# A change to a kernel

A Trainium2 kernel in raw Bass. Each change is traced through the code before it is run; then its result is given, and at the end why.

## The inputs

From the reference program:

~~~python
D_MODEL = 1024
BATCH = 1
SEQ = 512
DEPTH = 2
CHUNK = 64
Q_BLOCK = 128
N_MIXERS = 3
EPS = 1e-6
RET_HEADS = 4
RET_DK = D_MODEL
RET_DV = 2 * D_MODEL
RET_HK = RET_DK // RET_HEADS
RET_HV = RET_DV // RET_HEADS
RET_IN = 2 * RET_DK + 2 * RET_DV
ROPE_BASE = 10000.0
FOX_HEADS = 16
FOX_HD = 64
FOX_W = FOX_HEADS * FOX_HD
FOX_IN = 4 * FOX_W + FOX_HEADS
FOX_FORGET_BIAS = 2.0
GLA_HEADS = 4
GLA_DK = D_MODEL // 2
GLA_DV = D_MODEL
GLA_HK = GLA_DK // GLA_HEADS
GLA_HV = GLA_DV // GLA_HEADS
GLA_RANK = 16
GLA_TAU = 16.0
GLA_IN = 2 * GLA_DK + 2 * GLA_DV + GLA_RANK
MAX_POS_OFFSET = 100000
DEPTH_2 = 1
SB_HEADS = 8
SB_HEAD_DIM = 128
SB_WIDTH = SB_HEADS * SB_HEAD_DIM
SB_BLOCK = 128
GDN_HEADS = 8
GDN_HEAD_DIM = 128
GDN_WIDTH = GDN_HEADS * GDN_HEAD_DIM
GDN_CONV = 4
GDN_CHUNK = 64
PEER_HEADS = 8
PEER_N_KEYS = 128
PEER_N_EXPERTS = PEER_N_KEYS * PEER_N_KEYS
PEER_D_KEY = 256
PEER_HALF = PEER_D_KEY // 2
PEER_TOPK = 16
PEER_TOKEN_BLOCK = 128
def setup_inputs(seed=0):
    out = dict(first_inputs(seed))
    for name, value in second_inputs(seed + 1).items():
        if name != "x":
            out[name + "_2"] = value
    return out
def setup_inputs(seed=0):
    import zlib
    import numpy as np
    out = dict(_drawn_inputs(seed))
    spreads = {}
    factors = {'norm_g': 3.372,
     'fox_b_f': 2.947,
     'fox_q_gain': 8.0,
     'fox_k_gain': 8.0,
     'final_g': 3.359,
     'mix_norm_w_2': 3.047,
     'sb_q_norm_w_2': 26.807,
     'sb_k_norm_w_2': 26.07,
     'gdn_out_norm_w_2': 17.558,
     'ffn_norm_w_2': 26.44}
    for name, (base, spread) in spreads.items():
        noise = np.random.default_rng([zlib.crc32(name.encode()), seed]).standard_normal(out[name].shape)
        drawn = base * np.exp(spread * noise) if base else spread * noise
        out[name] = __import__('jax').numpy.asarray(drawn.astype(out[name].dtype))
    for name, factor in factors.items():
        out[name] = (out[name] * factor).astype(out[name].dtype)
    return out
~~~

## The kernel

This version passes the check below. Parts that the changes do not touch are left out, as marked.

~~~python
import math
from contextlib import ExitStack, contextmanager
import numpy as np
import concourse.bass as bass
import concourse.mybir as mybir
F32 = mybir.dt.float32
F32R = mybir.dt.float32r
BF16 = mybir.dt.bfloat16
I32 = mybir.dt.int32
U32 = mybir.dt.uint32
ALU = mybir.AluOpType
ACT = mybir.ActivationFunctionType
AX = mybir.AxisListType.X
P = 128
S = 512
D = 1024
TT = S // P
KT = D // P
CW = 512
KH = KT // 2
EPS = 1e-6
RET_HEADS, RET_HK, RET_HV, RET_DV = 4, 256, 512, 2048
FOX_HEADS, FOX_HD = 16, 64
SB_HEADS, SB_HD = 8, 128
GDN_HEADS, GDN_HD, CONV = 8, 128, 4
PEER_HEADS, PEER_KEYS, TOPK = 8, 128, 16
NEG = -1.0e30
JOIN_PIECES = 128
JOIN_ROWS = PEER_KEYS * PEER_KEYS * 2 // JOIN_PIECES
C_IDENT = 0
C_ONES = 128
C_HALF = 256
C_LE = 384
C_LT = 512
C_GT = 640
C_DIAG = 768
C_INV = 896
C_IOTA = 897
C_SEL = 913
C_WIDTH = C_SEL + FOX_HEADS * P
def shape_constants():
    r = np.arange(P)
    c = np.zeros((P, C_WIDTH), np.float32)
    c[:, C_IDENT:C_IDENT + P] = np.eye(P)
    c[:, C_ONES:C_ONES + P] = 1.0
    c[:, C_HALF:C_HALF + P] = (r[:, None] // 64) == (r[None] // 64)
    c[:, C_LE:C_LE + P] = r[:, None] <= r[None]
    c[:, C_LT:C_LT + P] = r[:, None] < r[None]
    c[:, C_GT:C_GT + P] = r[:, None] > r[None]
    c[:, C_DIAG:C_DIAG + P] = np.where(r[None] <= r[:, None], 0.0, NEG)
    c[:, C_INV] = np.float32(10000.0) ** (-np.arange(P, dtype=np.float32) / np.float32(P))
    c[:, C_IOTA:C_IOTA + TOPK] = np.arange(TOPK)
# ... lines 53 to 75 left out
        self.engine, self.sem, self.n, self.base = engine, sem, 0, 0
# ... lines 77 to 89 left out
def build(nc, a, out):
# ... lines 91 to 101 left out
    def sbuf(stack, name, shape, dt=F32, side=None):
        return stack.enter_context(nc.sbuf_tensor(name, shape, dt, side=side))
    raw = [sbuf(ctx, f"weights_raw{h}", [P, KH, CW], side="right") for h in range(2)]
    split_tiles = ctx.enter_context(ExitStack())
    whi = [sbuf(split_tiles, f"weights_high{h}", [P, KH, CW], F32R, side="right") for h in range(2)]
    wlo = [sbuf(split_tiles, f"weights_low{h}", [P, KH, CW], F32R, side="right") for h in range(2)]
# ... lines 108 to 113 left out
    pb = ctx.enter_context(nc.psum_tensor("proj_banks", [P, 4, CW], F32))
# ... lines 115 to 134 left out
    def load(sp, src, c, g, join=True):
        for h in range(2):
            sp.wait_ge(w_split[h], g + 1)
            sp.dma_start(raw[h][:, :, :], src(c, h)).then_inc(w_loaded[h], 16)
            if join:
                join_rows(sp)
    def load_chunks(sp, src, n, then=None):
        g0 = state["g"]
        for c in range(1, n):
            load(sp, src, c, g0 + c)
# ... lines 145 to 160 left out
    def stream(engine, split, n, *segments, ends=False):
        done = 0
        for first, count, body, *linked in list(segments) + [(n, 0, None)]:
            for lo, number, work, link in ((done, first - done, None, ()), (first, count, body, linked)):
# ... lines 165 to 168 left out
                with (link[0].loop(number // 2, link[1]) if link else rounds(engine, number // 2 - peel)) as i:
                    for slot in range(2):
                        split_second(split, lo + slot, i)
                        split_next(split, lo + slot, i)
                        if work is not None:
                            work(i, slot)
                if peel:
                    for slot in range(2):
                        split_second(split, n - 2 + slot)
                        if slot == 0:
                            split_next(split, n - 2)
                        if work is not None:
                            work(number // 2 - 1, slot)
            done = first + count
    def per_tile(engine, first, read):
        g0 = state["g"] + first
        def body(i, slot):
            for t in range(4):
                engine.wait_ge(tile_full[t], i * 2 + (g0 + slot + 2))
                read(i, slot, t).then_inc(tile_free[t], 1)
# ... lines 189 to 195 left out
    def project(pe, first, n, feature_major, act, split_k=False, ready=None):
        g0 = state["g"] + first
        a_hi, a_lo = act
        with rounds(pe, n // 2) as i:
            for slot in range(2):
                opens, closes = not (split_k and slot == 1), not (split_k and slot == 0)
                for h in range(2):
                    pe.wait_ge(w_split[h], i * 2 + (g0 + slot + 2))
                    for t in range(4):
                        if h == 0 and opens:
                            pe.wait_ge(tile_free[t], i * 2 + (g0 + slot + 1))
                        ts = slice(t * P, (t + 1) * P)
                        for k in range(KH):
                            kk = h * KH + k + (KT if split_k and slot else 0)
# ... lines 210 to 218 left out
                            last.then_inc(first_used, 1)
    def project_half(pe, c, h, act, feature_major=True, tiles=range(4), ready=None):
        g = state["g"] + c
        a_hi, a_lo = act
        pe.wait_ge(w_split[h], g + 2)
        for t in tiles:
            if h == 0:
                pe.wait_ge(tile_free[t], g + 1)
            ts = slice(t * P, (t + 1) * P)
            for k in range(KH):
                kk = h * KH + k
                if ready is not None and t == 0:
                    pe.wait_ge(ready, kk + 1)
                w_cols, a_cols = (ts, slice(0, S)) if feature_major else (slice(0, CW), ts)
                last = passes(pb[:, t, :], whi[h][:, k, w_cols], wlo[h][:, k, w_cols], a_hi[:, kk, a_cols],
                              a_lo[:, kk, a_cols], feature_major, h == 0 and k == 0, h == 1 and k == KH - 1)
            if h == 1:
                last.then_inc(tile_full[t], 1)
            elif t == 3:
                last.then_inc(first_used, 1)
    def stage_end(n):
# ... lines 240 to 246 stand in the diff
            self.src, self.parts, self.n = src, parts, n
            self.hi_ready, self.ready = sem(tag + "in_high_ready"), sem(tag + "in_ready")
        def high(self, tiles):
            for k in tiles:
                nc.scalar.copy(self.parts[0][:, k, :], self.src[:, k, :]).then_inc(self.hi_ready, 1)
        def low(self, tiles):
            for k in tiles:
                nc.vector.wait_ge(self.hi_ready, k + 1)
                nc.vector.tensor_tensor(self.parts[1][:, k, :], self.src[:, k, :],
# ... lines 256 to 262 stand in the diff
                                                            sem(tag + "on_y_ready"), sem(tag + "on_squares"),
                                                            sem(tag + "on_y_squares"))
        e_ready, root_done, first_root_done, diag_ready = (sem(tag + "on_e_ready"), sem(tag + "on_root"),
                                                           sem(tag + "on_first_root"), sem(tag + "on_diag_ready"))
        ht_full, ht_read, low_ready = sem(tag + "on_ht_full"), sem(tag + "on_ht_read"), sem(tag + "on_low_ready")
        shift_full, shift_ready = sem(tag + "on_shift_full"), sem(tag + "on_shift_ready")
        z, gain, trash, gy, dg, ss = work
        tiles = 2 * KT if split_k else KT
# ... lines 271 to 277 stand in the diff
            def half_of(half):
                return slice(half * CW, (half + 1) * CW)
            with nc.Block() as block:
                @block.sync
                def _(sp):
                    if x_from is not None:
                        sp.dma_start(x[:, :, :], x_from).then_inc(x_loaded, 16)
                    load(sp, w_src, 1, g0 + 1)
                    sp.wait_ge(inp.ready, tiles)
                    sp.dma_start(gain[:, :], gain_row.partition_broadcast(P)).then_inc(g_loaded, 16)
                    if first is not None:
                        sp.dma_start(first[1][:, :], first[0].partition_broadcast(P)).then_inc(f_loaded, 16)
                    for c in range(2, n):
                        load(sp, w_src, c, g0 + c)
                    load(sp, then, 0, g0 + n)
                @block.tensor
                def _(pe):
                    def half_product(c, h, of):
                        opens, closes = not (split_k and c % 2), not (split_k and c % 2 == 0)
                        pe.wait_ge(w_split[h], g0 + c + 2)
                        for t in of:
                            if h == 0 and opens:
                                pe.wait_ge(tile_free[t], g0 + c + 1)
                            for k in range(KH):
                                kk = h * KH + k + (KT if split_k and c % 2 else 0)
                                if t == 0:
                                    pe.wait_ge(inp.ready, kk + 1)
                                cols = slice(t * P, (t + 1) * P)
                                last = passes(pb[:, t, :], whi[h][:, k, :], wlo[h][:, k, :], inp.parts[0][:, kk, cols],
                                              inp.parts[1][:, kk, cols], False, opens and h == 0 and k == 0,
# ... lines 308 to 324 left out
                    if modulated:
                        for f in range(KT):
                            last = nc.tensor.matmul(pa[:, 0, f:f + 1], gate[0:1, f * P:(f + 1) * P], ones[0:1, 0:1],
# ... lines 328 to 341 left out
                def _(act):
                    def square(t):
                        act.wait_ge(tile_free[t], stored(1))
                        act.wait_ge(inp.ready, tiles)
                        if t:
                            act.wait_ge(sq_done, t)
                            if first is not None:
# ... lines 349 to 351 left out
                        if first is None:
# ... lines 353 to 358 left out
                        nc.scalar.activation(trash[:, :], first[2][:, t, :], ACT.Square, accum_out=ss[:, 1, t:t + 1]
# ... lines 360 to 379 left out
                    inp.high(range(KH))
                    for c in range(n):
                        split_second(high, c)
                        if c == 0:
                            inp.high(range(KH, tiles))
# ... lines 385 to 395 left out
                def _(dve):
                    link = Steps(dve, step)
                    def store(c, t):
# ... lines 399 to 401 left out
                        if gate is None:
                            nc.vector.tensor_tensor(x[:, t, cols], pb[:, t, :], x[:, t, cols], ALU.add
                                                    ).then_inc(tile_free[t], per_half)
                            return
                        link(nc.vector.tensor_tensor(gy[:, t % 2, :], pb[:, t, :],
                                                     gate[:, 2 * D + half * CW:2 * D + (half + 1) * CW], ALU.mult))
                        nc.vector.tensor_tensor(x[:, t, cols], x[:, t, cols], gy[:, t % 2, :], ALU.add
                                                ).then_inc(tile_free[t], per_half)
                    def offset(t):
                        if first is not None:
                            dve.wait_ge(sq_done, t + 1)
                            nc.vector.tensor_scalar(ss[:, 2, t:t + 1], ss[:, 0, t:t + 1], EPS / D, EPS * EPS,
                                                    ALU.mult, ALU.add).then_inc(e_ready, 1)
                    def scales(t):
                        dve.wait_ge(root_done, t + 1)
                        root = ss[:, 5, t:t + 1] if first is not None else roots[:, t:t + 1]
                        link(nc.vector.reciprocal(root, ss[:, 3, t:t + 1]))
                        nc.vector.tensor_scalar_mul(dg[:, t, :], ident, root).then_inc(diag_ready, 1)
                        if first is not None:
                            dve.wait_ge(first_root_done, t + 1)
                            link(nc.vector.reciprocal(roots[:, t:t + 1], ss[:, 4, t:t + 1]))
                    def keep_low(m):
                        dve.wait_ge(ht_read, m + 1)
                        if modulated:
                            for f in range(4):
                                k, cols = 4 * (m % 2) + f, slice(m // 2 * P, (m // 2 + 1) * P)
                                last = nc.vector.scalar_tensor_tensor(
                                    into[1][:, k, cols], pa[:, m % 4, f * P:(f + 1) * P], shift[:, k:k + 1],
                                    into[0][:, k, cols].bitcast(F32), ALU.add, ALU.subtract)
# ... lines 431 to 435 left out
                    inp.low(range(KH))
                    if x_from is not None:
                        dve.wait_ge(x_loaded, 16)
                    for c in range(n):
                        split_second(low, c)
                        if c == 0:
                            inp.low(range(KH, tiles))
                        split_next(low, c)
                        if c == 0:
                            dve.wait_ge(inp.ready, tiles)
                            dve.wait_ge(g_loaded, 16)
                            if modulated:
                                dve.wait_ge(shift_full, 1)
                                nc.vector.tensor_copy(shift, pa[:, 0, 0:KT]).then_inc(shift_ready, 1)
                                nc.vector.scalar_tensor_tensor(gain[:, :], gate[:, D:2 * D], 1.0, gain[:, :],
                                                               ALU.add, ALU.mult).then_inc(gain_ready, 1)
                            elif first is not None:
                                dve.wait_ge(f_loaded, 16)
                                nc.vector.tensor_tensor(gain[:, :], gain[:, :], first[1][:, :], ALU.mult
# ... lines 455 to 476 left out
                def _(pool):
                    pool.wait_ge(inp.ready, tiles)
                    if modulated or first is not None:
# ... lines 480 to 482 left out
                    for half in range(2):
                        cols = half_of(half)
                        for t in range(TT):
                            pool.wait_ge(tile_free[t], stored(half))
                            if first is not None:
                                nc.gpsimd.tensor_tensor(first[2][:, t, cols], x[:, t, cols], first[1][:, cols], ALU.mult
# ... lines 489 to 492 left out
    def retention(mod, gate_row, then, right):
# ... lines 494 to 501 left out
        with ExitStack() as st:
# ... lines 503 to 509 left out
            with ExitStack() as st2:
                parts = input_parts(st2, "h0_", KT)
# ... lines 512 to 523 left out
                scale_sum = mod[:, 2 * D:3 * D]
# ... lines 525 to 527 left out
                def sums(q):
                    if q < 2:
                        return gate_sum[:, q * CW:(q + 1) * CW]
                    return mod[:, (q - 2) * CW:(q - 1) * CW] if q < 6 else gate_sum[:, (q - 6) * CW:(q - 5) * CW]
# ... lines 532 to 553 left out
                with nc.Block() as block:
                    @block.sync
                    def _(sp):
# ... lines 557 to 586 left out
                        sp.dma_start(mod[0:1, 0:2 * D], a["mod_b"][1:2, 0:2 * D]).then_inc(bias_loaded, 16)
# ... lines 588 to 608 left out
                    def _(pool):
                        nc.gpsimd.memset(mod[:, 0:2 * D], 0.0).then_inc(cleared, 1)
# ... lines 611 to 615 left out
                    def _(pe):
# ... lines 617 to 657 left out
                        project_half(pe, 0, 0, parts, tiles=range(0, 2), ready=h_ready)
# ... lines 659 to 661 left out
                        project_half(pe, 0, 0, parts, tiles=range(2, 4))
# ... lines 663 to 673 left out
                    def _(dve):
                        link = Steps(dve, step)
                        def sum_scale(half):
                            c = 2 + half
                            for k in range(KT):
# ... lines 679 to 684 left out
                                last = nc.vector.scalar_tensor_tensor(out_cols, early[c][:, k, :], cols[:, k:k + 1],
                                                                      out_cols, ALU.mult, ALU.add)
                                last.then_inc(sum_ready, 1) if k == KT - 1 else link(last)
                        def affine_columns(half, of_shift, of_scale):
                            ks = slice(4 * half, 4 * half + 4)
                            dve.wait_ge(pc_full, 2 * half + 2)
                            nc.vector.tensor_tensor(shift[:, ks], of_shift, cols[:, KT + 4 * half:KT + 4 * half + 4],
                                                    ALU.add)
                            link(nc.vector.tensor_tensor(scale[:, ks], of_scale,
                                                         cols[:, 2 * KT + 4 * half:2 * KT + 4 * half + 4], ALU.add))
                            link(nc.vector.scalar_tensor_tensor(scale[:, ks], scale[:, ks], 1.0,
                                                                cols[:, 3 * KT + 4 * half:3 * KT + 4 * half + 4],
                                                                ALU.add, ALU.mult))
                        def modulate(k):
                            if k >= 2:
                                dve.wait_ge(h_ready, k - 1)
                            nc.vector.tensor_scalar(tmp[:, k % 2, :], xt[:, k, :], scale[:, k:k + 1], shift[:, k:k + 1],
                                                    ALU.mult, ALU.add).then_inc(tmp_ready, 1)
# ... lines 703 to 706 left out
                        def sum_unit(u):
# ... lines 708 to 717 left out
                            for k in range(KH):
                                last = nc.vector.scalar_tensor_tensor(
                                    sums(q), late[u % 4][:, k, :], cols[:, half * KH + k:half * KH + k + 1], sums(q),
                                    ALU.mult, ALU.add)
                                last.then_inc(unit_done, 1) if k == KH - 1 else link(last)
                        def rotate(c):
                            i, slot = c // 2, c % 2
                            for pair in range(2):
# ... lines 726 to 735 left out
                                to = 4 * (2 * slot + pair) + 2 * i
                                nc.vector.tensor_tensor(qk[:, to, :], t1[:, 0, :], t1[:, 1, :], ALU.subtract)
                                link(nc.vector.tensor_tensor(qk[:, to + 1, :], t1[:, 2, :], t1[:, 3, :], ALU.add))
# ... lines 739 to 748 left out
                        for part in (c1, c2, c3):
                            link(nc.vector.scalar_tensor_tensor(ang[:, :], turn[:, :], -part, ang[:, :],
                                                                ALU.mult, ALU.add))
# ... lines 752 to 758 left out
                        link(nc.vector.tensor_tensor(quarter[:, :], quarter[:, :], turn[:, :], ALU.add))
# ... lines 760 to 796 left out
                    def _(act):
# ... lines 798 to 800 left out
                        def keep(qs):
                            for q in qs:
                                b = (q if q < 2 else q - 2) % 4
                                act.wait_ge(mod_full, q + 1)
                                to = mod[:, 2 * D + q * CW:2 * D + (q + 1) * CW] if q < 2 else sums(q)
# ... lines 806 to 854 left out
            with ExitStack() as st2:
                dec = sbuf(st2, "decay", [P, 2, S])
                sc = sbuf(st2, "ret_st", [P, 2, TT, S])
                bn = sbuf(st2, "ret_bn", [P, 6])
                mv = sbuf(st2, "ret_mv", [P, RET_HEADS * TT, 4])
                nrm = sbuf(st2, "ret_nrm", [P, 2, CW])
# ... lines 861 to 966 left out
            parts = input_parts(right, "h1_", KT, "right")
            output_norm("ret_", ret_out_src, 4, qk, then, parts, work, a["norm_g"][1], gate=mod, modulated=True,
                        split_k=True, x_from=a["x"][0].rearrange("(t p) d -> p t d", p=P))
# ... lines 970 to 974 left out
    def head_norm(tag, tiles, n_tiles, sq_ones, count, columns_of, eps_of_sum=False):
        sq_ready, ss_full, root_ready, scaled, step = (sem(tag + "sq"), sem(tag + "ss"), sem(tag + "hroot"),
                                                       sem(tag + "hscaled"), sem(tag + "hstep"))
        with ExitStack() as st:
            sq = sbuf(st, tag + "hsq", [P, 4, S])
            rt = sbuf(st, tag + "hrt", [P, 8, S])
            with nc.Block() as block:
                @block.scalar
                def _(act):
                    for n0 in range(0, n_tiles, 4):
                        group = range(n0, n0 + 4)
                        for n in group:
                            if n >= 4:
                                act.wait_ge(ss_full, n - 3)
                            nc.scalar.activation(sq[:, n % 4, :], tiles[:, n, :], ACT.Square).then_inc(sq_ready, 1)
# ... lines 990 to 1008 left out
                def _(dve):
                    for n in range(n_tiles):
                        dve.wait_ge(root_ready, n + 1)
                        gain = columns_of(n)
                        nc.vector.scalar_tensor_tensor(tiles[:, n, :], tiles[:, n, :],
                                                       1.0 if gain is None else gain, rt[:, n % 8, :],
                                                       ALU.mult, ALU.mult).then_inc(scaled, 1)
    def forgetting(mod, gate_row, then, parts, right, right2):
# ... lines 1017 to 1020 left out
        with ExitStack() as st:
# ... lines 1022 to 1034 left out
            with ExitStack() as st2:
                sq = sbuf(st2, "fox_sq", [P, 4, S])
# ... lines 1037 to 1039 left out
                wf_r = sbuf(st2, "fox_wf_split", [P, 2, KT, ROWS], F32R)
# ... lines 1041 to 1056 left out
                with nc.Block() as block:
                    @block.sync
                    def _(sp):
                        sp.dma_start(mod[:, 2 * D:3 * D], gate_row[0].partition_broadcast(P)).then_inc(gate_loaded, 16)
# ... lines 1061 to 1148 left out
                    def _(dve):
# ... lines 1150 to 1171 left out
                        nc.vector.tensor_tensor(sel[:, :, :], cst[:, 0:H].unsqueeze(2).broadcast_to([P, H, P]),
                                                cst[:, 32:32 + H].unsqueeze(2).broadcast_to([P, H, P]), ALU.add)
# ... lines 1174 to 1185 left out
                        link(nc.vector.tensor_tensor_scan(ncum[:, :], zf[:, 3, :], zf[:, 0, :], 0.0, ALU.mult, ALU.add))
# ... lines 1187 to 1282 left out
            right.close()
# ... lines 1284 to 1287 left out
            with ExitStack() as st2:
                WIDTH = sum(S - j * P for j in range(TT))
                pt = sbuf(st2, "fox_pt", [P, 2, 2, WIDTH])
                inv = sbuf(st2, "fox_inv", [P, 2, S])
# ... lines 1292 to 1295 left out
                def weights(m, half, j):
                    first = sum(S - jj * P for jj in range(j))
                    return pt[:, m % 2, half, first:first + S - j * P]
# ... lines 1299 to 1363 left out
                            dve.wait_ge(o_full, m + 1)
                            nc.vector.tensor_tensor(sg[down, m, :], sg[down, m, :], pa[down, 3, :], ALU.mult
                                                    ).then_inc(down_read, 1)
                            dve.wait_ge(sums_ready, 2 * m + 1)
                            nc.vector.tensor_tensor(sg[up, m, :], sg[up, m, :], pa[up, 2, :], ALU.mult
                                                    ).then_inc(o_read, 1)
                            dve.wait_ge(sums_ready, 2 * m + 2)
                            nc.vector.reciprocal(inv[:, m % 2, :], inv[:, m % 2, :]).then_inc(inv_ready, 1)
                            dve.wait_ge(inv_ready, m + 1)
                            dve.wait_ge(down_read, m + 1)
                            dve.wait_ge(o_read, m + 1)
                            nc.vector.tensor_tensor(sg[:, m, :], sg[:, m, :], inv[:, m % 2, :], ALU.mult
                                                    ).then_inc(scaled_gate, 1)
            attention.close()
            osb = sbuf(right2[0], "o_sb", [P, SB_HEADS, S], side="right")
            parts = input_parts(right2[1], "h2_", KT, "right")
            z = sbuf(st, "nf_z", [P, TT, D])
            gain, first_gain = mod[:, 0:D], mod[:, D:2 * D]
            trash = sbuf(st, "nf_sq", [P, D])
            gy = sbuf(st, "fox_gy", [P, 2, CW])
            dg = sbuf(st, "nf_diag", [P, TT, P])
# ... lines 1385 to 1391 stand in the diff
        H = SB_HEADS
        q = osb
        final_normed = osb[:, :, :].rearrange("p (t b) n -> p t (b n)", b=2)
        x_scaled = sem("x_scaled")
        with ExitStack() as st:
            k_ = sbuf(st, "sb_k", [P, H, S])
            v = sbuf(st, "sb_v", [P, TT, D])
            gains = sbuf(st, "sb_gains", [P, 3])
            gq_loaded, gk_loaded, g_ready = sem("sb_gq_loaded"), sem("sb_gk_loaded"), sem("sb_gains_ready")
            sq_ready, ss_full, ln_done, root_ready, scaled = (sem("sb_sq_ready"), sem("sb_ss"), sem("sb_ln"),
                                                              sem("sb_root"), sem("sb_scaled"))
            g0 = state["g"]
            with ExitStack() as st2:
                sq = sbuf(st2, "sb_sq", [P, 8, S])
                rt = sbuf(st2, "sb_rt", [P, 8, S])
                def head(i):
                    return q[:, i, :] if i < H else k_[:, i - H, :]
                with nc.Block() as block:
                    @block.sync
                    def _(sp):
                        sp.dma_start(gains[:, 0:1], a["sb_q_norm_w_2"][0].rearrange("(p o) -> p o", o=1)
# ... lines 1413 to 1504 left out
            with ExitStack() as st2:
                B, RING, EXACT = 3, 4, 30.0
                ln1 = sbuf(st2, "sb_ln1", [P, 2, 10 * P])
                soft = sbuf(st2, "sb_soft", [P, 2, 10 * P])
                at_ = sbuf(st2, "sb_a", [P, 2, 10 * P])
                zc = sbuf(st2, "sb_z", [P, RING, 10 * P])
                from_here = sbuf(st2, "sb_from_here", [P, P])
                mask_r, ident_r = sbuf(st2, "sb_mask", [P, P], F32R), sbuf(st2, "sb_ident", [P, P], F32R)
# ... lines 1513 to 1519 left out
                def of_tile(tile_, h, j, first=0):
                    lo = first_of[bank_of[j]] + col_of[j]
                    return tile_[:, h % 2, lo + first * P:lo + S - j * P]
                def part(tile_, h, b, ring=2):
                    return tile_[:, h % ring, first_of[b]:first_of[b] + width[b]]
                with nc.Block() as block:
# ... lines 1526 to 1610 left out
                    def _(dve):
# ... lines 1612 to 1637 left out
                        nc.vector.tensor_tensor(from_here[:, :], cst[:, C_GT:C_GT + P], ident, ALU.add
# ... lines 1639 to 1651 left out
                    def _(pool):
# ... lines 1653 to 1659 left out
                        def sums_so_far(h):
                            for n, j in enumerate((2, 1)):
# ... lines 1662 to 1664 left out
                                nc.gpsimd.tensor_tensor(of_tile(soft, h, j, 1), of_tile(soft, h, j, 1),
                                                        of_tile(soft, h, j + 1), ALU.add).then_inc(acc_ready, 1)
# ... lines 1667 to 1672 left out
    def delta_inputs(parts, qkv, sc, sig, osb, o_away, z_away, then):
# ... lines 1674 to 1677 left out
        with ExitStack() as st:
            pre = sbuf(st, "gdn_pre_conv", [P, 4, S + CONV - 1])
            acc = sig[:, KT:KT + 4, :]
# ... lines 1681 to 1685 left out
            zg = sig[:, 0:KT, :].rearrange("p (t b) n -> p t (b n)", b=2)
# ... lines 1687 to 1707 left out
            with nc.Block() as block:
# ... lines 1709 to 1779 left out
                def _(dve):
# ... lines 1781 to 1797 left out
                    nc.vector.tensor_tensor(tmp[:, 1, :, :], a_in,
                                            row[:, 1, :].unsqueeze(2).broadcast_to([P, GDN_HEADS, TT]), ALU.add
# ... lines 1800 to 1804 left out
                    link(nc.vector.scalar_tensor_tensor(tmp[:, 0, :, :], tmp[:, 1, :, :], 0.0, sc[:, :, 2, :],
                                                        ALU.max, ALU.add))
# ... lines 1807 to 1811 left out
                    def convolve(c, tiles):
                        for t in tiles:
# ... lines 1814 to 1816 left out
                            for tap in range(CONV):
# ... lines 1818 to 1821 left out
                                elif tap < CONV - 1:
                                    link(nc.vector.scalar_tensor_tensor(acc[:, t, :], shifted, wcol, acc[:, t, :],
                                                                        ALU.mult, ALU.add))
                                else:
                                    nc.vector.scalar_tensor_tensor(acc[:, t, :], shifted, wcol, acc[:, t, :],
                                                                   ALU.mult, ALU.add).then_inc(acc_ready, 1)
# ... lines 1828 to 1844 left out
                def _(act):
# ... lines 1846 to 1859 left out
                    def gate_silu(c, tiles):
                        for t in tiles:
# ... lines 1862 to 1913 left out
    def delta_rule(qkv, sc, sig, osb, z_put):
# ... lines 1915 to 1925 left out
        with ExitStack() as st:
            masks = sbuf(st, "inv_masks", [P, LV, P])
            att, kw = (sig[:, j * H:(j + 1) * H, :].rearrange("p h (c n) -> p h c n", c=TT) for j in range(2))
# ... lines 1929 to 1946 left out
            with nc.Block() as block:
# ... lines 1948 to 2119 left out
                def _(dve):
# ... lines 2121 to 2162 left out
                    def corrected(n):
                        c, h = n // H, n % H
                        dve.wait_ge(ks_full, n - H + 1)
                        nc.vector.scalar_tensor_tensor(u[:, h, :], pa[:, n % 3, 0:P], sc[:, h, 4, c:c + 1], vb(h, c),
                                                       ALU.mult, ALU.add).then_inc(u_ready, 1)
                    def next_state(n):
# ... lines 2169 to 2173 left out
                        elif c + 1 < TT:
                            nc.vector.scalar_tensor_tensor(su[:, h, :], su[:, h, :], sc[:, h, 0, c:c + 1], added,
                                                           ALU.mult, ALU.add).then_inc(state_ready, 1)
                        if c == 0:
                            nc.vector.tensor_copy(qh(h, c), pb[:, 1 + n % 3, 0:P]).then_inc(o_ready, 1)
                        else:
                            dve.wait_ge(qs_ready, n - H + 1)
                            nc.vector.tensor_tensor(qh(h, c), qs[:, h, :], pb[:, 1 + n % 3, 0:P], ALU.add
# ... lines 2182 to 2239 left out
    def gates(parts, qkv, sig, osb, ogt, o_away, z_away, then):
# ... lines 2241 to 2246 left out
        with ExitStack() as st:
# ... lines 2248 to 2255 left out
            with nc.Block() as block:
# ... lines 2257 to 2287 left out
                def _(dve):
                    link = Steps(dve, hstep)
                    split_second(low, 0)
                    for t in range(TT):
                        dve.wait_ge(sq_done, t + 1)
                        nc.vector.tensor_reduce(ss[:, 0, t, :], heads(sq[:, t % 2, :]), AX, ALU.add
# ... lines 2294 to 2308 left out
                    for c in range(1, n):
                        split_second(low, c)
                        split_next(low, c)
                        for t in range(2 * c - 4, 2 * c - 2) if c >= 2 else ():
                            dve.wait_ge(tr_full, 2 * t + 1)
                            nc.vector.tensor_copy(ogt[:, 0:4, t * P:(t + 1) * P],
# ... lines 2315 to 2317 left out
                def _(act):
# ... lines 2319 to 2322 left out
                        nc.scalar.activation(heads(sq[:, t % 2, :]), left[:, :, t, :], ACT.Square).then_inc(sq_done, 1)
                    split_next(high, 0)
                    act.wait_ge(ss_ready, TT)
                    nc.scalar.activation(ss[:, 1, :, :], ss[:, 0, :, :], ACT.Sqrt, scale=1.0 / GDN_HD,
                                         bias=eps[:, 0:1]).then_inc(root_ready, 1)
                    for c in range(n):
                        if c:
                            split_second(high, c)
                            split_next(high, c)
                        for t in range(2 * c - 4, 2 * c - 2) if c >= 2 else ():
                            act.wait_ge(tr_full, 2 * t + 2)
                            nc.scalar.copy(ogt[:, 4:8, t * P:(t + 1) * P],
                                           pa[:, (2 * t + 1) % 4, :].rearrange("p (f c) -> p f c", f=4)
                                           ).then_inc(odd_read, 1)
                        for t in range(4):
                            act.wait_ge(tile_full[t], g0 + c + 2)
                            nc.scalar.activation(sig[:, 4 * c + t, :], pb[:, t, :], ACT.Sigmoid
                                                 ).then_inc(tile_free[t], 1)
            stage_end(n)
    def merge(sig, osb, osb_tile, right, ogt, x_from, then):
        n = D // CW
# ... lines 2344 to 2352 stand in the diff
                        load_chunks(sp, w, n, following)
                    @block.tensor
                    def _(pe):
                        project(pe, 0, n, True, inp.parts, ready=inp.ready)
                    @block.scalar
                    def _(act):
                        inp.high(range(KH))
                        split_second(high, 0)
                        inp.high(range(KH, KT))
                        split_next(high, 0)
                        split_second(high, 1)
                        split_next(high, 1)
                    @block.vector
                    def _(dve):
                        per_chunk = per_tile(dve, 0, read)
                        inp.low(range(KH))
                        split_second(low, 0)
                        inp.low(range(KH, KT))
                        split_next(low, 0)
                        per_chunk(0, 0)
                        split_second(low, 1)
                        split_next(low, 1)
# ... lines 2375 to 2396 stand in the diff
        n = 2 * D // CW
        H, NQ, HK, GE = PEER_HEADS, 2 * PEER_HEADS, PEER_HEADS * TOPK, 4
        PRE = 16
        SETS = PRE // GE
        NG = HK // GE
        HALF = HK // 2
        eidx = sbuf(st, "eidx", [P, TT, HK], I32)
        gate = sbuf(st, "egate", [P, TT, HK])
        sc = sbuf(st, "peer_sc", [P, TT, NQ, P])
        sc2 = sbuf(st, "peer_sc2", [P, 2, P])
        v12 = sbuf(st, "peer_v", [P, NQ, TOPK])
        i12 = sbuf(st, "peer_i", [P, NQ, TOPK], U32)
        cand = sbuf(st, "peer_cand", [P, TOPK * TOPK])
        cand2 = sbuf(st, "peer_cand2", [P, TOPK * TOPK])
        vals = sbuf(st, "peer_vals", [P, H, TOPK])
        cidx = sbuf(st, "peer_cidx", [P, H, TOPK], U32)
        part = sbuf(st, "peer_part", [P, HALF], U32)
        partf = sbuf(st, "peer_partf", [P, HALF])
        i12f = sbuf(st, "peer_if", [P, H, TOPK])
        hot = sbuf(st, "peer_hot", [P, HALF, TOPK])
        ef = sbuf(st, "peer_ef", [P, 2, HALF])
# ... lines 2418 to 2440 left out
        def top_pairs(h):
            link(nc.vector.tensor_tensor(cand[:, :].rearrange("p (i j) -> p i j", i=TOPK),
                                         v12[:, 2 * h, :].unsqueeze(2).broadcast_to([P, TOPK, TOPK]),
                                         v12[:, 2 * h + 1, :].unsqueeze(1).broadcast_to([P, TOPK, TOPK]), ALU.add))
# ... lines 2445 to 2449 left out
        def experts(t, first, heads=4):
            hs, n_of = slice(first, first + heads), heads * TOPK
            last = nc.vector.tensor_tensor(
                gate[:, t, first * TOPK:first * TOPK + n_of].rearrange("p (h k) -> p h k", k=TOPK),
                vals[:, hs, :], vals[:, hs, 0:1].broadcast_to([P, heads, TOPK]), ALU.subtract)
            if (first + heads) % 4 == 0:
                last.then_inc(top_ready, 1)
            link(nc.vector.tensor_copy(i12f[:, 0:2 * heads, :], i12[:, 2 * first:2 * first + 2 * heads, :]))
            flat = cidx[:, hs, :].rearrange("p h k -> p (h k)")
            by_head = i12f[:, 0:2 * heads, :].rearrange("p (h s) k -> p h s k", s=2)
            for table, (shift, op) in enumerate(((4, ALU.logical_shift_right), (TOPK - 1, ALU.bitwise_and))):
# ... lines 2461 to 2468 left out
                link(nc.vector.tensor_reduce(ef[:, table, 0:n_of], hot[:, 0:n_of, :], AX, ALU.add))
            link(nc.vector.scalar_tensor_tensor(ef[:, 0, 0:n_of], ef[:, 0, 0:n_of], float(PEER_KEYS), ef[:, 1, 0:n_of],
                                                ALU.mult, ALU.add))
            nc.vector.tensor_copy(eidx[:, t, first * TOPK:first * TOPK + n_of], ef[:, 0, 0:n_of]).then_inc(eidx_ready, 1)
        def softmax(t, half):
            nc.vector.wait_ge(e_ready, 2 * t + half + 1)
            g3 = gate[:, t, half * HALF:(half + 1) * HALF].rearrange("p (h k) -> p h k", k=TOPK)
            link(nc.vector.tensor_reduce(den[:, 0, :], g3, AX, ALU.add))
            link(nc.vector.reciprocal(den[:, 1, :], den[:, 0, :]))
            link(nc.vector.tensor_tensor(g3, g3, den[:, 1, :].unsqueeze(2).broadcast_to([P, 4, TOPK]), ALU.mult))
        def exponentials(t, half):
            nc.scalar.wait_ge(top_ready, 2 * t + half + 1)
            part_of = gate[:, t, half * HALF:(half + 1) * HALF]
            nc.scalar.activation(part_of, part_of, ACT.Exp).then_inc(e_ready, 1)
        gelu_done, coef_ready, diag_ready, v_used, y_added = (
            sem("gelu_done"), sem("coef_ready"), sem("diag_ready"), sem("v_used"),
            sem("y_added"))
        dot_done, h_placed = sem("dot_done"), sem("peer_h_placed")
        x_back = [sem(f"x_back{t}") for t in range(TT)]
        out_stored = [sem(f"out_stored{t}") for t in range(TT)]
        LAST = TT * NG - 1
        SEGMENTS = ((0, 2), (2, 4))
        with ExitStack() as st2:
            kt_ = sbuf(st2, "peer_keys_t", [P, NQ, P])
        right.close()
        split_tiles.close()
        with ExitStack() as st2:
            over_split = sbuf(st2, "rows_over_split", [P, 8, D], side="right")
            over_parts = sbuf(st2, "rows_over_parts", [P, 8, D], side="right")
            qt = spare[:, 0:4, :]
            keys = ur0[:, 0:NQ * P // D, :].rearrange("p j (q n) -> p (j q) n", n=P)
            k1_loaded, k2_loaded, kt_full, kt_read, s_full = (sem("keys1_loaded"), sem("keys2_loaded"),
                                                              sem("keys_t_full"), sem("keys_t_read"),
                                                              sem("peer_s_full"))
            dots = sbuf(st2, "dots", [P, SETS, GE])
            coef = sbuf(st2, "coef", [P, SETS, GE])
            diag = spare[:, 0:4, :].rearrange("p s (e n) -> p s e n", e=GE)
            def hp(t):
                return (pb[:, 0:2, :] if t % 2 else pa[:, 2:4, :]).rearrange("p b n -> p (b n)")
            def sums(t, half):
                return pb[:, 2 + half, :] if t % 2 else pa[:, half, :]
            def pair(s, e):
                flat = lambda ap: ap.rearrange("p b n -> p (b n)")
                slot = s * GE + e
                if slot in (7, 8):
                    return flat(raw[slot - 7][:, :, :])
                if slot < 5:
                    return flat((ur0[:, 0:2, :], ur0[:, 2:4, :], spare[:, 4:8, :], h3[:, 0:2, :], h3[:, 2:4, :])[slot])
                return flat((x[:, 0:2, :], x[:, 2:4, :], None, None, over_split[:, 2:4, :], over_split[:, 6:8, :],
                             over_parts[:, 0:2, :], over_parts[:, 4:6, :], over_parts[:, 2:4, :],
                             over_parts[:, 6:8, :], over_split[:, 0:2, :])[slot - 5])
            def u_row(s, e):
# ... lines 2521 to 2523 left out
            with nc.Block() as block:
# ... lines 2525 to 2557 left out
                def _(pe):
# ... lines 2559 to 2577 left out
                    for c in range(1, n):
                        project_half(pe, c, 0, parts, tiles=range(0, 2))
                        scores(c - 1)
                        project_half(pe, c, 0, parts, tiles=range(2, 4))
# ... lines 2582 to 2591 left out
                def _(dve):
# ... lines 2593 to 2610 left out
                    def scores_of(t, g, rows=(0, GE)):
                        for e in range(*rows):
                            dve.wait_ge(pair_loaded[g % SETS][e], 16 * ((t * NG + g) // SETS + 1))
                            nc.vector.tensor_tensor_reduce(
                                out=u_row(g % SETS, e), in0=u_row(g % SETS, e), in1=hp(t),
                                scale=1.0, scalar=0.0, op0=ALU.mult, op1=ALU.add,
# ... lines 2617 to 2626 left out
                    def weights_of(t, g, lo=0, hi=GE, segment=0):
                        dve.wait_ge(gelu_done, t * NG + g + 1 + segment)
                        nc.vector.tensor_tensor(coef[:, g % SETS, lo:hi], coef[:, g % SETS, lo:hi],
                                                gate[:, t, g * GE + lo:g * GE + hi], ALU.mult).then_inc(coef_ready, 1)
                    def add_rows(t):
                        dve.wait_ge(v_used, PRE + (t + 1) * NG * GE)
                        dve.wait_ge(x_back[t], 16)
                        for half in range(2):
                            cols = slice(half * CW, (half + 1) * CW)
                            last = nc.vector.tensor_tensor(xr[:, cols], xr[:, cols],
                                                           sums(t, half), ALU.add)
# ... lines 2638 to 2752 left out
    with ctx:
# ... lines 2754 to 2759 left out
        with ExitStack() as st:
            mod = sbuf(st, "mod", [P, 3 * D])
            parts = retention(mod, gate_row, columns(a["fox_w_in"][0]), h1_tiles)
            osb, parts = forgetting(mod, gate_row, columns(a["w_in_2"][0]), parts, h1_tiles, (osb_tile, h2_tiles))
        recycle_semaphores()
        stick_breaking(parts, osb, x_away, columns(a["w_in_2"][0], 3 * D))
        with ExitStack() as st:
            sig = sbuf(st, "sig", [P, 2 * KT, S])
            with ExitStack() as st2:
                qkv = sbuf(st2, "gdn_qkv", [P, 3 * GDN_HEADS, S])
                sc = sbuf(st2, "gdn_cols", [P, GDN_HEADS, 5, TT])
                z_put = delta_inputs(parts, qkv, sc, sig, osb, o_away, z_away, columns(a["w_in_2"][0], 7 * D + 2 * GDN_HEADS))
                delta_rule(qkv, sc, sig, osb, z_put)
                ogt = x[:, :, :].rearrange("p t (b n) -> p (t b) n", b=2)
                gates(parts, qkv, sig, osb, ogt, o_away, z_away, columns(a["w_branch_sb_2"][0]))
            h2_tiles.close()
            parts, h3 = merge(sig, osb, osb_tile, h3_tiles, ogt, x_away, columns(a["peer_w_q_2"][0]))
            recycle_semaphores()
            peer(st, parts, h3_tiles, h3, sig[:, 0:KT, :], x_away, h_away)
_INS = ["x", "c", "positions", "mod_w", "mod_b", "norm_g", "ret_w_in", "ret_w_out", "fox_w_in", "fox_b_f",
        "fox_q_gain", "fox_k_gain", "fox_w_out", "final_g", "mix_norm_w_2", "w_in_2", "sb_q_norm_w_2",
# ... lines 2781 to 2791 left out
    given.update(consts=consts, decay=decay, inv_masks=inv_masks)
# ... lines 2793 to 2800 left out
~~~

## The check

Each version is built for the chip and then run in the instruction-level simulator with its race detector on. The run must end, and the outputs must be finite and agree with the reference within bounds. A version can fail by a data race, a semaphore race, a deadlock, NaN or inf, wrong values, a read of memory that it has not written, or a refusal by the build. The simulator fills memory that was never written with NaN and refuses most reads of bytes that still belong to an earlier tile.

## Change 1, to the kernel above

~~~diff
--- before.py
+++ after.py
@@ -240,7 +240,9 @@
         state["g"] += n
     def at(i, slot, t, n=1):
         return bass.ds(i * 8 + (slot * 4 + t), n)
-    def input_parts(st, tag, tiles, side=None):
+    def input_parts(st, tag, tiles, side=None, lead=0):
+        if lead:
+            sbuf(st, tag + "lead", [P, lead // 4], side=side)
         return tuple(sbuf(st, tag + part, [P, tiles, S], F32R, side) for part in ("high", "low"))
     class InputSplit:
         def __init__(self, tag, src, parts, n):
@@ -256,7 +258,7 @@
                                         self.parts[0][:, k, :].bitcast(F32), ALU.subtract
                                         ).then_inc(self.ready, 1)
     def output_norm(tag, w_src, n, src, then, into, work, gain_row, gate=None, modulated=False, first=None,
-                    split_k=False, x_from=None):
+                    split_k=False, x_from=None, lead=0):
         step, x_loaded, g_loaded, f_loaded = (sem(tag + "on_out_step"), sem(tag + "on_x_loaded"), sem(tag + "on_gain_loaded"),
                                               sem(tag + "on_first_gain_loaded"))
         gain_ready, z_ready, y_ready, sq_done, y_sq_done = (sem(tag + "on_gain_ready"), sem(tag + "on_z_ready"),
@@ -271,7 +273,7 @@
         per_half = n // 2
         shift = ss[:, 6:8, :].rearrange("p j t -> p (j t)") if modulated else None
         with ExitStack() as st:
-            inp = InputSplit(tag, src, input_parts(st, tag + "in_", tiles), tiles)
+            inp = InputSplit(tag, src, input_parts(st, tag + "in_", tiles, lead=lead), tiles)
             g0 = state["g"]
             def stored(half):
                 return g0 + (half + 1) * per_half - 1 + 2
@@ -1385,7 +1387,7 @@
             ss = sbuf(st, "nf_ss", [P, 6, TT])
             y = osb[:, :, :].rearrange("p (t b) n -> p t (b n)", b=2)
             output_norm("fox_", then_out, 2, sg, then, parts, (z, gain, trash, gy, dg, ss), a["mix_norm_w_2"][0],
-                        gate=mod, first=(a["final_g"], first_gain, y))
+                        gate=mod, first=(a["final_g"], first_gain, y), lead=192)
         return osb, parts
     def stick_breaking(parts, osb, x_away, then):
         n = 3 * D // CW
@@ -2344,9 +2346,9 @@
         w_gdn, w_out = columns(a["w_branch_gdn_2"][0]), columns(a["w_out_2"][0])
         w_sb = columns(a["w_branch_sb_2"][0])
         mstep = sem("merge_step")
-        def branch(tag, src, w, following, read):
+        def branch(tag, src, w, following, read, lead):
             with ExitStack() as st2:
-                inp = InputSplit(tag, src, input_parts(st2, tag + "in_", KT), KT)
+                inp = InputSplit(tag, src, input_parts(st2, tag + "in_", KT, lead=lead), KT)
                 with nc.Block() as block:
                     @block.sync
                     def _(sp):
@@ -2375,22 +2377,22 @@
                         per_chunk(0, 1)
             stage_end(n)
         branch("sb_branch_", osb, w_sb, w_gdn, lambda i, slot, t: nc.vector.tensor_tensor(
-            sig[:, 4 * slot + t, :], sig[:, 4 * slot + t, :], pb[:, t, :], ALU.mult))
+            sig[:, 4 * slot + t, :], sig[:, 4 * slot + t, :], pb[:, t, :], ALU.mult), 32)
         osb_tile.close()
         link = Steps(nc.vector, mstep)
         def add(i, slot, t):
             m = 4 * slot + t
             link(nc.vector.tensor_tensor(sig[:, KT + m, :], sig[:, KT + m, :], pb[:, t, :], ALU.mult))
             return nc.vector.tensor_tensor(sig[:, m, :], sig[:, m, :], sig[:, KT + m, :], ALU.add)
-        branch("gdn_branch_", ogt, w_gdn, w_out, add)
-        parts = input_parts(right, "h3_", KT, "right")
+        branch("gdn_branch_", ogt, w_gdn, w_out, add, 160)
+        parts = input_parts(right, "h3_", KT, "right", lead=160)
         with ExitStack() as st:
             z = sig[:, KT:2 * KT, :].rearrange("p (t b) n -> p t (b n)", b=2)
             gain, trash = (sbuf(st, "n3_" + k, [P, D]) for k in ("gain", "sq"))
             dg = sbuf(st, "n3_diag", [P, TT, P])
             ss = sbuf(st, "n3_ss", [P, 6, TT])
             output_norm("merge_", w_out, n, sig, then, parts, (z, gain, trash, None, dg, ss), a["ffn_norm_w_2"][0],
-                        x_from=x_from)
+                        x_from=x_from, lead=64)
         return parts, z
     def peer(st, parts, right, h3, spare, x_away, h_away):
         assert state["joined"] == JOIN_PIECES
~~~

### Trace

1. Hunks in order.
   - `input_parts` gains `lead`. When it is nonzero, a tile `tag + "lead"` of `[P, lead // 4]` F32 is allocated first, on the same stack and side as the high and low tiles.
   - `output_norm` gains `lead`.
   - `output_norm` passes it to its own `tag + "in_"` parts on the left side.
   - The fox call uses `lead=192`.
   - `branch` gains `lead` and passes it on.
   - The sb branch uses 32 and the gdn branch 160. The right-side `h3_` parts use 160, and the merge `output_norm` uses 64.
   - No instruction, semaphore or PSUM bank changes; only SBUF addresses move.

2. Helper: are the name and shape legal? `sbuf(st, tag + "lead", [P, lead // 4], side=side)` gives widths 48, 8, 40, 40 and 16 floats. The names are `fox_in_lead`, `sb_branch_in_lead`, `gdn_branch_in_lead`, `h3_lead` and `merge_in_lead`, all distinct. Every lead is a multiple of 32 bytes, so the F32R tiles behind it stay 4-byte aligned. The Trainium skill (SBUF page) asks only that an operand start at a multiple of its element size. The pad is never read, so its NaN fill reaches nothing. The returned tuple is still (high, low), because the lead stands outside it.

3. Calls: every printed call of `branch` supplies the sixth positional argument, 32 after the first lambda and 160 after `add`. The retention calls and the `h2_` call omit `lead` and get 0, so `h1_`, `h0_` and `h2_` do not grow. No TypeError arises.

4. Space in the fox `output_norm`. Visible bytes per partition:
   - raw 16384, split 32768
   - x 16384 (taken as four 1024-float rows), mod 12288
   - osb 16384, h2 parts 32768
   - z 16384, trash 4096, gy 4096, dg 2048, ss 96
   - sg 16384 (eight 512-float tiles), in parts 32768

   The sum is 202848, and 203040 with the lead. The usable amount is about 208 KiB, or 212992. The constants tile is left out, so the total cannot be formed. Growth is 192 bytes and nothing printed shows that it crosses the limit.

5. Left-side leads in `branch` and the merge `output_norm`: does anything alias those parts by position? `inp.parts` is reached only through its own tiles, and the stack ends with the phase. The tiles allocated before it in `st` do not move. No printed name overlays them while they are in use.

6. Right-side `h3_` lead: who else lives there by position? In `peer`, `right.close()` and `split_tiles.close()` run first. Then `over_split` and `over_parts`, each `[P, 8, D]` or 32768 bytes, are allocated with `side="right"`. The block after that still runs `project_half(pe, c, 0, parts, ...)`, which reads `whi`, `wlo` and `parts`. The new tiles therefore overlay live old ones on purpose, and the exact addresses matter.

7. Addresses before the change. The right side is taken as growing downward: raw, whi0, whi1, wlo0, wlo1, then h3 high (16384), then h3 low (16384). `over_split` covers the four split tiles, with rows 6:8 = whi0, 4:6 = whi1, 2:4 = wlo0 and 0:2 = wlo1. `over_parts` covers h3 exactly. Rows 0:2 = low k 0..3, 2:4 = low k 4..7, 4:6 = high k 0..3 and 6:8 = high k 4..7.

8. Does the slot table confirm that layout? `pair` lists slots 9 and 10 as `over_split[:, 2:4]` and `[:, 6:8]`, which are wlo0 and whi0. Slots 11 and 12 are `over_parts[:, 0:2]` and `[:, 4:6]`, which are k 0..3 of low and high. All four are exactly the operands of h = 0, since `kk = h * KH + k` gives 0..3. Slots 13 and 14 are the k 4..7 pieces, and slot 15 is wlo1. The order follows the death of the operands: h = 0 first, h = 1 after.

9. Addresses after the change. The lead takes the 160 bytes just under wlo1, so high and low slide down by 160. `over_parts` is allocated after the close, without a lead, and does not slide. Call the new low base L; `over_parts` row 0 starts at L + 160.
   - Rows 0:2 cover L+160 to L+8352. Low k = 4 begins at L + 4·2048 = L+8192, so slot 11 now covers its first 160 bytes, tokens 0..39.
   - With high base H = L+16384, rows 4:6 start at L+160+16384 = H+160 and end at H+8352. Slot 12 therefore covers tokens 0..39 of high k = 4.

10. Who reads those bytes late? In chunk c, `project_half(pe, c, 1, parts)` reads `a_hi[:, 4, a_cols]` and `a_lo[:, 4, a_cols]` with `a_cols = slice(0, S)`, since `feature_major` defaults to True. For the last chunk, c = 3 (n = 2·1024/512 = 4), this comes after h = 0 closes with `last.then_inc(first_used, 1)` at t == 3. An h = 0 completion does not cover the h = 1 matmuls.

11. Can the row loads start that early? Groups 0..3 of tile 0 are 16 experts, which is head 0 alone. Its queries come from chunk 0, through `scores(c - 1)` inside the chunk loop, so indices can be ready while later chunks project. The pool lines holding the gathers and their waits are left out. A gate on the end of h = 1 would hide the overlap, but the printed split of slots 9..12 from 13..15 serves only a gate on h = 0.

12. Other shifted overlaps. Slot 13 (rows 2:4) gains the first 160 bytes of high k = 0, and slot 14 gains the pad. Both go after h = 1, when all of `parts` is dead. The lowest 160 bytes of low fall outside `over_parts`, which is harmless. `over_split` is unmoved.

13. Weighing. The builder calls and the left-side pads close, apart from a fox space total that cannot be formed. The `h3_` pad breaks the match between `over_parts` and h3: gathers into slots 11 and 12 would overwrite low and high k = 4 while TensorE may still read them in the last h = 1 half. A DMA write and a matmul read with no order between them is what the race detector would be expected to report first, ahead of wrong queries. The remaining doubt is the unseen pool wait. The forecast is a data race.

Verdict before the run: it fails with a data race (chance of passing: 15 in 100).

### Result

The version failed with a data race.

~~~text
RaceCondition: Single-core race (core 0)
WRITE(rows_over_parts) without proper synchronization with prior op READ(h3_low) which is PE instruction #7212, but this WRITE is only synchronized with PE instructions through #7199. The current op is SDMA packets on SWDGE queue 0 (qPoolDynamic) engines 0,1,2,3,4,5,6,7,8,9,10,11,12,13,14,15 (#11 on engine 0).
Prior Instruction I-14536 :  PE Matmult out=[dt.float32@proj_banks_set+512:[[2048, 128], [1, 512]]] in=[dt.float32r@h3_low_set+2048:[[4096, 128], [1, 512]], dt.float32r@weights_high1_set+128:[[2048, 128], [1, 128]]] start_tensor_calc=False stop_tensor_calc=False tile_size=(128, 128) tile_position=(0, 0) 
Current Instruction I-20268 :  PL DMACopy out=[dt.float32@rows_over_parts_set:[[8192, 128], [1, 2048]]] in=[dt.float32@joined_rows_set:[[2048, 16384], [1, 2048]], dt.uint32@eidx_set+11:[[512, 128], [1, 1]], R[Pool_last_index_20266]] queue=qPoolDynamic mode=Copy oob_is_err=True cce_op=AluOpType.bypass single_packet=False ant_dge_precooked=False  update:S[pair_loaded2_3]+=16
~~~

## Trying a fix

Step 9 found this: the write at offset 0 of `rows_over_parts`, `eidx_set+11` and `pair_loaded2_3`, is slot 11, and the read at `h3_low_set+2048` is k = 4. The overlay needs the same 160-byte lead, which keeps the shifted `h3_` tiles.

~~~diff
--- before.py
+++ after.py
@@ -2497,4 +2497,5 @@
         with ExitStack() as st2:
             over_split = sbuf(st2, "rows_over_split", [P, 8, D], side="right")
+            sbuf(st2, "rows_over_lead", [P, 40], side="right")
             over_parts = sbuf(st2, "rows_over_parts", [P, 8, D], side="right")
             qt = spare[:, 0:4, :]
~~~

The 40-float pad lies between `over_split` and `over_parts`, as `h3_lead` lay between the split tiles and `h3_`. Rows 0:2 and 4:6 then end where k = 4 begins. The overlay again covers exactly the closed parts, a footprint that already fitted beside `peer_keys_t`. The right side holds 160 bytes more than without the pad, and `dots` and `coef` are small. A later fault hidden by the race is the remaining doubt, a small one. Chance of passing: 91 in 100.

The patched version passed the check.

The run confirms that with the 40-float pad `over_parts` raises no race and the fox leads fit; the version was not run on a chip. The patch cures the fault: it moves addresses and adds no wait. It gives up 160 bytes per partition during the row loads and no part of the change. The literals `lead=160` and `[P, 40]` now have to agree by hand; one shared name would bind them. No run tested each lead alone.

## Why change 1 failed

The rule comes from this code's overlay: a tile that reuses another's bytes by position may touch only operands whose last read its wait covers. Before the change `over_parts` had the base of h3 low, and rows 0:2 and 4:6 covered k 0..3 exactly, all operands of the h = 0 half. That match was the only protection visible for k = 4; the Pool's wait is left out, but the message shows that the order it gives ends at PE instruction #7199, before the read of low k = 4 at #7212.

A chip could be harmed: the overview page of the Trainium skill says engines run in parallel unless a semaphore orders them, so expert rows may enter the query matmuls. This was not run.

The trace in hindsight. Steps 7 to 10 decided it, and they hold: the downward layout, the shifted range of slot 11 and the late read in the h = 1 half.

Step 11 rested on the left-out Pool waits and inferred a gate on h = 0; "only synchronized with PE instructions through #7199" agrees with it. The failing run also settles step 4's space doubt, since that version built and ran. Slot 12's overlap with high k = 4 and step 12's slots 13 and 14 are named by no message; the patched version realigns all three.

To carry over. When padding moves a tile whose bytes a later tile reuses by position, recompute the start of both and check each reused slice against the last read of every piece it now touches; here 160 bytes pushed a slice into an operand that its wait did not cover.
